# A change to a kernel

A Trainium2 kernel in raw Bass. Each change is traced through the code before it is run; then its result is given, and at the end why.

## The inputs

From the reference program:

~~~python
D_MODEL = 1024
BATCH = 1
SEQ = 256
DEPTH = 2
N_Q_HEADS = 8
N_KV_HEADS = 2
HEAD_DIM = 64
Q_GROUP = N_Q_HEADS // N_KV_HEADS
WINDOW = 128
BLOCK = 128
ROPE_THETA = 500000.0
ROT_DIM = HEAD_DIM // 4
ATTN_WIDTH = N_Q_HEADS * HEAD_DIM
KV_WIDTH = N_KV_HEADS * HEAD_DIM
NEG_INF = -1e30
CONV_WIDTH = D_MODEL // 2
CONV_K = 3
SSM_WIDTH = D_MODEL // 2
SSM_GROUP = 16
SSM_GROUPS = SSM_WIDTH // SSM_GROUP
SSM_STATE = 64
DT_MIN = 1e-3
DT_MAX = 1e-1
N_BRANCH = 3
GATE_WIDTH = N_BRANCH * D_MODEL
FFN_HIDDEN = -(-8 * D_MODEL // (3 * 256)) * 256
NORM_EPS = 1e-6
IN_SIZES = (ATTN_WIDTH, KV_WIDTH, KV_WIDTH, CONV_WIDTH, CONV_WIDTH, CONV_WIDTH, SSM_WIDTH, GATE_WIDTH)
IN_COLS = sum(IN_SIZES)
IN_SPLITS = tuple(int(v) for v in np.cumsum(IN_SIZES)[:-1])
EPS = 1e-6
CHUNK = 128
RET_HEADS = 4
RET_DK = 256
RET_DV = 512
RET_QK = RET_HEADS * RET_DK
RET_V = RET_HEADS * RET_DV
ROPE_BASE = 10000.0
SSD_INNER = 2 * D_MODEL
SSD_HEADDIM = 64
SSD_GROUPS = 4
SSD_STATE = 128
def setup_inputs(seed=0):
    out = dict(first_inputs(seed))
    for name, value in second_inputs(seed + 1).items():
        if name != "x":
            out[name + "_2"] = value
    return out
def setup_inputs(seed=0):
    import zlib
    import numpy as np
    out = dict(_drawn_inputs(seed))
    spreads = {}
    factors = {'b_gate': 5.222,
     'attn_sinks': 2.931,
     'ssm_a_re': 8.0,
     'ssm_b_re': 3.067,
     'ssm_b_im': 3.123,
     'ssm_c_re': 3.103,
     'ssm_c_im': 3.126,
     'conv_b_2': 2.879,
     'd_skip_2': 5.741,
     'ssd_norm_w_2': 3.835,
     'norm_ffn_w_2': 2.796,
     'final_norm_w_2': 2.89}
    for name, (base, spread) in spreads.items():
        noise = np.random.default_rng([zlib.crc32(name.encode()), seed]).standard_normal(out[name].shape)
        drawn = base * np.exp(spread * noise) if base else spread * noise
        out[name] = __import__('jax').numpy.asarray(drawn.astype(out[name].dtype))
    for name, factor in factors.items():
        out[name] = (out[name] * factor).astype(out[name].dtype)
    return out
~~~

## The kernel

This version passes the check below. Parts that the changes do not touch are left out, as marked.

~~~python
from contextlib import ExitStack
import concourse.bass as bass
from concourse import mybir
ALU = mybir.AluOpType
ACT = mybir.ActivationFunctionType
AX_X = mybir.AxisListType.X
F32 = mybir.dt.float32
F32R = mybir.dt.float32r
BF16 = mybir.dt.bfloat16
P = 128
T = 256
D = 1024
KD = D // P
DEPTH = 2
EPS = 1e-6
SLAB = 1024
RING = 4
AHEAD = 3
FF = 22
# ... lines 20 to 27 left out
PAIRS = 16
PC = 32
# ... lines 30 to 47 left out
for _name, _n in (("g_mix", KD), ("g_ffn", KD), ("b_gate", 24), ("conv_w", 3 * N1), ("d", N1),
                  ("sink", HEADS), ("a_re", PAIRS), ("a_im", PAIRS), ("log_dt", PAIRS),
                  ("b_re", PAIRS * PC), ("b_im", PAIRS * PC), ("c_re", PAIRS * PC), ("c_im", PAIRS * PC)):
# ... lines 51 to 147 left out
        23: (("scores", 0), ("scores", 1), ("mask", 0), ("scores", 2), ("mask", 1), ("mask", 2)),
        24: (("turn",),),
        25: (("scores", 3), ("mask", 3)),
        26: (("scores", 4), ("scores", 5)),
        27: (("mask", 4),),
        28: (("out_power", 0), ("scores", 6)),
        29: (("mask", 5), ("mask", 6)),
        30: (("scores", 7), ("out_power", 1), ("mask", 7)),
        31: (("maxima",),),
        32: (("out_power", 2), ("out_power", 3)),
        35: (("softmax",), ("normalize",), ("cx",), ("ssm_y",)),
        36: (("pt", 0), ("pt", 1), ("pt_copy", 0), ("pt_copy", 1)),
        37: (("pv", 0), ("pv", 1), ("pv_copy", 0)),
        38: (("pt", 2), ("pt", 3), ("pt_copy", 2), ("pt_copy", 3), ("pv", 2), ("pv", 3), ("pv_lo", 0), ("pv_lo", 1)),
        39: (("pv_copy", 1), ("pt", 4), ("pt", 5), ("pt_copy", 4), ("pt_copy", 5)),
        40: (("pv", 4), ("pv", 5), ("pv_copy", 2), ("pt", 6), ("pt", 7), ("pt_copy", 6), ("pt_copy", 7)),
        41: (("gelu",), ("gelu_lo",), ("pv_lo", 2)),
        43: (("pv_lo", 3),),
        44: (("pv", 6), ("pv", 7), ("pv_copy", 3)),
    },
)
def tasks1(n):
    return [t for i in range(FI0) for t in (("slab", i),) + ORDER1[n].get(i, ())]
def tasks2():
    after = {0: ("mean",), 1: ("roots",), 2: ("tok",), 3: ("h", 0), 4: ("h", 1), 5: ("h", 2), 6: ("h", 3), 7: ("lows",),
             8: ("plain",), 9: ("moved",), 10: ("dt",), 11: ("dt_copy",), 12: ("dt_rows",), 13: ("softplus",)}
    out = []
    for i in range(X20):
        out.append(("slab", i))
        if i in after:
            out.append(after[i])
        if i == 4:
            out.append(("values", 0))
        if i == 13:
            out.append(("dt_act",))
    ret = {}
    for h in range(RH):
        for n, step in ((1, "ret_s"), (3, "ret_y"), (4, "ret_a"), (6, "ret_m")):
            ret[6 * h + n] = (step, h)
    for n in range(XB):
        out.append(("slab", X20 + n))
        if n in ret:
            out.append(ret[n])
        if n == 19:
            out.append(("ret_rs", 0, 3))
    for b in range(NI):
        out.append(("slab", GR20 + b))
        if b == 0:
            out.append(ret[XB])
        if b == 2:
            out.append(("ret_rs", 3, 4))
        if b == 3:
            out.append(("dt_sums",))
        if b % 2:
            out.append(("xdt", b // 2))
    after = {}
    for b in range(NI):
        i = RO_S + 3 * (b // 2) + b % 2
        after.setdefault(i, []).extend([("sums", b)] if b % 2 == 0 else [])
        after.setdefault(i + 1, []).extend([("sums", b + 1)] if b % 2 == 0 else [])
        after.setdefault(i, []).append(("pair", b))
        after.setdefault(i + 1 + b % 2, []).extend([("pair_y", b), ("z_mul", b)])
        after.setdefault(i + 2 + b % 2, []).append(("z_sq", b))
        if b % 4 == 3:
            after.setdefault(i + 3, []).append(("z_a", b // 4))
            after.setdefault(i + (6 if b < NI - 1 else 5), []).append(("z_m", b // 4))
            after.setdefault(i + (7 if b < NI - 1 else 6), []).append(("z_rs", b // 4))
    for g in range(SG):
        after.setdefault(Z20 + 3 + 3 * g, []).append(("cb", g))
    for j, i in enumerate(Z_SLOTS):
        after.setdefault(i, []).append(("z_norm", j))
    for j, i in reversed(list(enumerate(Z_SLOTS))):
        after.setdefault(i + 1, []).insert(0, ("z_cast", j))
    after.setdefault(Z_SLOTS[-1] + 1, []).append(("z_low", NI - 1))
    for i in range(Z20, FI_S2):
        out += [("slab", i)] + after.get(i, [])
    return out
P_N = max(P1_N, P2_N)
P_FIRST = 2 * KD
C1_FIRST = C1["rope_c"][0]
# ... lines 228 to 245 stand in the diff
        work_at = top[0]
        work = place("work", [P, KD, T])
        norm_at = top[0]
        root = place("root", [P, T])
        rinv = place("rinv", [P, T])
        rtmp = place("rtmp", [P, T])
        zpad_at = top[0]
        zpad = place("zpad", [P, 8 + T])
        sel = place("sel", [P, SH], F32R)
        c1_at = top[0]
        c1 = place("c1", [P, C1_N])
        p_at = top[0]
        p1 = place("p1", [P, P_N])
        fac = place("fac", [P, 2 * STEP, PAIRS])
# ... lines 260 to 273 stand in the diff
        vrow = in_arena("vrow", 33792, [P, 2, P])
        prob = in_arena("prob", 34816, [P, HEADS, TRI])
        zs = in_arena("zs", 47104, [P, 2, PAIRS, CH])
        tm = in_arena("tm", 55296, [P, 2, PAIRS * CH])
        xst = in_arena("xst", 63488, [P, 2, PAIRS, CH])
        cab = in_arena("cab", 71680, [P, 2, PAIRS, PC])
        turn = in_arena("turn", 75776, [P, 2, PAIRS, CH])
        decay = in_arena("decay", 83968, [P, PAIRS, CH])
        probt = in_arena("probt", 88064, [P, 2, TRI])
        vt = in_arena("vt", 88064, [P, T])
        o_hi = in_arena("o_hi", 91136, [P, N1, T], F32R)
        o_lo = in_arena("o_lo", 95232, [P, N1, T], F32R)
        ccx = in_arena("ccx", 99328, [P, 2, T])
        cy = in_arena("cy", 101376, [P, 2, T])
        branch = in_arena("branch", 75776, [P, 2, 2 * T])
        cv_hi = in_arena("cv_hi", 103424, [P, N1, T], F32R)
        cv_lo = in_arena("cv_lo", 107520, [P, N1, T], F32R)
        ysg = in_arena("ysg", 55296, [P, N1, T])
        ys_hi = in_arena("ys_hi", 59392, [P, N1, T], F32R)
        ys_lo = in_arena("ys_lo", 47104, [P, N1, T], F32R)
        glu = in_arena("glu", 51200, [P, 2, 2 * T])
        yv = in_arena("yv", 34816, [P, N1, T])
        yv_hi = in_arena("yv_hi", 38912, [P, N1, T], F32R)
        yv_lo = in_arena("yv_lo", 43008, [P, N1, T], F32R)
        bt = in_arena("bt", 55296, [P, 2, PAIRS, P])
        bs = [in_arena("bs_re", 16384, [P, PAIRS, STEP, PC]), in_arena("bs_im", 91136, [P, PAIRS, STEP, PC])]
        lag = in_arena("lag", 91136, [P, PAIRS, STEP, PC])
        ce = [in_arena("ce_re", 47104, [P, PAIRS, STEP, PC]), in_arena("ce_im", 75776, [P, PAIRS, STEP, PC])]
        u4 = place("u4", [P, N1, 4, CH], at=work_at)
        ptmp = in_arena("ptmp", 45056, [P, 2, PAIRS * PC])
        tiny = in_arena("tiny", 49152, [P, 32, PAIRS])
        sqm = in_arena("sqm", 88064, [P, KD, T])
        r1 = in_arena("r1", 96256, [P, T])
        m2 = in_arena("m2", 97280, [P, T])
        soft = place("soft", [P, 10, 2, HEADS], at=work_at + 4096)
        qt = in_arena("qt", 0, [P, 2 * RH, T])
        kt = in_arena("kt", 8192, [P, 2 * RH, T])
        vr = in_arena("vr", 16384, [P, 2, NI * P])
        r_hi = in_arena("r_hi", 0, [P, NI, T], F32R)
        r_lo = in_arena("r_lo", 16384, [P, NI, T], F32R)
        sgs = in_arena("sgs", 16384, [P, KD, T])
        m_hi = in_arena("m_hi", 0, [P, KD, T], F32R)
        m_lo = in_arena("m_lo", 8192, [P, KD, T], F32R)
        rp = in_arena("rp", 32768, [P, 2, TRI])
        rdec = in_arena("rdec", 35840, [P, RH, TRI])
        lseg = in_arena("lseg", 41984, [P, 2, TRI])
        xs = in_arena("xs", 45056, [P, NI, T])
        xdt = in_arena("xdt", 61440, [P, 2, NI * P])
        sq2 = in_arena("sq2", 61440, [P, 4, T])
        sqz = in_arena("sqz", 35840, [P, 4, T])
        s_hi = in_arena("s_hi", 61440, [P, NI, T], F32R)
        yr = in_arena("yr", 77824, [P, NI, T])
        s_lo = in_arena("s_lo", 77824, [P, NI, T], F32R)
        zq = in_arena("zq", 32768, [P, T])
        mt = in_arena("mt", 94208, [P, 2, TRI])
        wdt_hi = in_arena("wdt_hi", 94208, [P, KD, SH], F32R)
        wdt_lo = in_arena("wdt_lo", 95232, [P, KD, SH], F32R)
        cv = in_arena("cv", 97280, [P, 2, T])
        sums = in_arena("sums", 97280, [P, TRI], F32R)
        dth = in_arena("dth", 99328, [P, T])
        ms = in_arena("ms", 99328, [P, 4, T])
        rr = in_arena("rr", 103424, [P, 4, T])
        sg = in_arena("sg", 107520, [P, 2, T])
        pr = in_arena("pr", 109568, [P, 2, T])
        dts = place("dts", [P, 12, 2, SH], at=norm_at)
        bc = place("bc", [P, 2, SG, T], at=work_at)
        c2 = place("c2", [P, C2_N], at=c1_at + 4 * C1["rope_c"][0])
        p2 = p1
        cbm = place("cbm", [P, SG, TRI], at=p_at + 4 * P2_N)
        above_at = c1_at + 4 * (C1["rope_c"][0] + C2_N)
        above = place("above", [P, P], BF16, at=above_at)
        unit = place("unit", [P, P], BF16, at=above_at + 2 * P)
        assert P2_N + SG * TRI <= P1_N and C2_N + P <= C1_N - C1["rope_c"][0]
        def par1(name, a=0, b=None):
            lo, hi = P1[name]
            return p1[:, lo + a:hi if b is None else lo + b]
        def par2(name, a=0, b=None):
            lo, hi = P2[name]
            return p2[:, lo + a:hi if b is None else lo + b]
        def con1(name):
            return c1[:, C1[name][0]:C1[name][1]]
        def con2(name):
            return c2[:, C2[name][0]:C2[name][1]]
        acc = [ctx.enter_context(nc.psum_tensor(f"acc{i}", [P, 512], F32)) for i in range(4)]
        mid = [ctx.enter_context(nc.psum_tensor(f"mid{i}", [P, 512], F32)) for i in range(4)]
        def sem(name):
            return ctx.enter_context(nc.semaphore(name))
        landed = [sem(f"landed{i}") for i in range(RING)]
        hi_done = sem("hi_done")
        lo_v = sem("lo_v")
        used = sem("used")
        out = [sem(f"out{i}") for i in range(4)]
        consts = sem("consts")
        tables_in = sem("tables_in")
        gains_in = sem("gains_in")
        x_in = [sem(f"x_in{j}") for j in range(2)]
        start_hi = sem("start_hi")
        start_lo = sem("start_lo")
        v_sum = sem("v_sum")
        sum_ok = sem("sum_ok")
        v_gain2 = sem("v_gain2")
        sqm_ok = sem("sqm_ok")
        v_sumb = sem("v_sumb")
        sumb_ok = sem("sumb_ok")
        meanb_ok = sem("meanb_ok")
        v_m2 = sem("v_m2")
        logb_ok = sem("logb_ok")
        rootb_ok = sem("rootb_ok")
        v_normb = sem("v_normb")
        pe_tok = sem("pe_tok")
        a_tok = sem("a_tok")
        consts2 = sem("consts2")
        decays = sem("decays")
        params = sem("params")
# ... lines 388 to 486 left out
        class Layer:
            def __init__(self, second, n):
# ... lines 489 to 493 left out
                self.ffn = n * FF + (DEPTH * FF if second else 0)
        def wait_used(eng, at, i):
            eng.wait_ge(used, at.slab + (i + 1 + RING))
# ... lines 497 to 510 left out
        def _(sp):
# ... lines 512 to 518 left out
            for slot in range(2, RING):
# ... lines 520 to 522 left out
            with sp.Fori(1, TOTAL // RING + 1) as it:
                for slot in range(RING):
                    sp.wait_ge(lo_v, it * RING + (slot + 1 - RING))
                    load(it * RING + slot, slot)
# ... lines 527 to 531 left out
            for slot in range(RING):
                sp.wait_ge(landed[slot], 16 * (TOTAL // RING + 1))
# ... lines 534 to 537 left out
        def _(pe):
# ... lines 539 to 549 left out
            def products(at, i, dst, col, width, ks, hi, lo, first=True, last=True, need=None):
                slot = i % RING
                for j, k in enumerate(ks):
# ... lines 553 to 555 left out
                    wh, wl = w_hi[:, slot, a:a + P], w_lo[:, slot, a:a + P]
# ... lines 557 to 560 left out
            def slab_normed(at, i, t):
                weights_of(at, i)
                bank(at, t)
                slot, dst = i % RING, acc[t % 4][:, 0:T]
                for k in range(KD):
                    a = slice(k * P, k * P + P)
                    pe.wait_ge(hhi_ok, at.split * 4 + (k // 2 + 1))
                    mm(dst, w_hi[:, slot, a], h_hi[:, k, :], start=k == 0, stop=False)
                    mm(dst, w_lo[:, slot, a], h_hi[:, k, :], start=False, stop=False)
                for k in range(KD):
                    pe.wait_ge(h_ok, at.split * 4 + (k // 2 + 1))
                    last = mm(dst, w_hi[:, slot, k * P:k * P + P], h_lo[:, k, :], start=False, stop=k == KD - 1)
                last.then_inc(used, 1)
            def slab_raw(at, i, t, ready_hi, ready_lo):
                weights_of(at, i)
                bank(at, t)
                slot, dst = i % RING, acc[t % 4][:, 0:T]
                for k in range(KD):
                    a = slice(k * P, k * P + P)
                    pe.wait_ge(ready_hi, at.split * KD + (k + 1))
                    mm(dst, w_hi[:, slot, a], g_hi[:, k, :], start=k == 0, stop=False)
                    mm(dst, w_lo[:, slot, a], g_hi[:, k, :], start=False, stop=False)
                for k in range(KD):
                    pe.wait_ge(ready_lo, at.split * KD + (k + 1))
                    last = mm(dst, w_hi[:, slot, k * P:k * P + P], g_lo[:, k, :], start=False, stop=k == KD - 1)
# ... lines 586 to 590 left out
            def part_k4(at, i, t, ks, hi, lo, need=None):
                slot = i % RING
                for k in ks:
                    if need is not None:
                        need(k)
                    for b in range(2):
                        dst = acc[t % 4][:, b * T:(b + 1) * T]
                        a = k * 2 * P + b * P
                        wh, wl = w_hi[:, slot, a:a + P], w_lo[:, slot, a:a + P]
# ... lines 600 to 607 left out
            def mixed_slabs(at, i):
                for ks in ((0, 1, 2, 3), (4, 5), (6, 7)):
                    for n in range(3):
# ... lines 611 to 613 left out
                        slot, dst = (i + n) % RING, acc[(i + n) % 4][:, 0:T]
                        for k in ks:
                            pe.wait_ge(v_mlo, at.n * 4 + (k // 2 + 1))
                            wh, wl = w_hi[:, slot, k * P:(k + 1) * P], w_lo[:, slot, k * P:(k + 1) * P]
# ... lines 618 to 628 left out
            def slab_rows(at, i):
                c, j = divmod(i - V20, 4)
                weights_of(at, i)
                for r in range(2):
# ... lines 633 to 636 left out
                    for b in range(2):
                        k = 2 * j + b
                        wh = w_hi[:, i % RING, b * VCOLS:(b + 1) * VCOLS]
                        wl = w_lo[:, i % RING, b * VCOLS:(b + 1) * VCOLS]
# ... lines 641 to 643 left out
                        hh, hl = g_hi[:, k, r * P:(r + 1) * P], g_lo[:, k, r * P:(r + 1) * P]
# ... lines 645 to 648 left out
            def ffn(at, second):
                si, ti, so, to = ffn_layout(second)
                slab_raw(at, si, ti, gain_hi, gain_lo)
                for j in range(1, 4):
                    slab_k8(at, si + j, ti + j, None, g_hi, g_lo)
                    if j == 1:
                        mean(at, 1)
                with pe.Fori(1, FF // 2) as it:
                    now = Later(at, it, 4, 4)
                    for j in range(4):
                        slab_k8(now, si + j, ti + j, None, g_hi, g_lo)
                def act_ready(k):
                    pe.wait_ge(ff_lo, at.ffn + (k + 1))
                for n in range(KD):
                    slabs_long(at, so + 3 * n, to + n, 3, FF, f_hi, f_lo, act_ready if n == 0 else None)
# ... lines 664 to 679 left out
            def s5_lag(at):
# ... lines 681 to 683 left out
                for pair in range(PAIRS):
                    for i in range(STEP):
                        dst = mid[0][PC * i:PC * i + PC, pair * PC:(pair + 1) * PC]
                        mm(dst, bs[0][:, pair, i, :], cab[:, 0, pair, :], start=True, stop=False, tile_position=(0, PC * i))
                        last = mm(dst, bs[1][:, pair, i, :], cab[:, 1, pair, :], start=False, stop=True,
                                  tile_position=(0, PC * i))
                last.then_inc(pe_lag, 1)
            def s5_in(at, j):
# ... lines 692 to 697 left out
                for part in range(2):
                    for blk in range(N1):
                        cols = slice((part * N1 + blk) * CH, (part * N1 + blk + 1) * CH)
                        for c in range(4):
                            rows = slice(PC * c, PC * c + PC)
                            last = mm(mid[q][rows, cols], bt[:, part, 4 * blk + q, rows], u4[:, blk, q, :], start=True, stop=True,
                                      tile_position=(0, PC * c))
                last.then_inc(pe_bu, 1)
            def s5_out(at):
# ... lines 707 to 710 left out
                for blk in range(N1):
                    for j in range(STEP):
                        for q in range(4):
                            pair = blk * 4 + q
                            at_col = (blk % 2) * T + j * CH
                            dst = mid[2 + blk // 2][PC * q:PC * q + PC, at_col:at_col + CH]
                            mm(dst, lag[:, pair, j, :], u4[:, blk, q, :], start=True, stop=False, tile_position=(0, PC * q))
                            mm(dst, ce[0][:, pair, j, :], xst[:, 0, pair, :], start=False, stop=False, tile_position=(0, PC * q))
                            last = mm(dst, ce[1][:, pair, j, :], xst[:, 1, pair, :], start=False, stop=True,
                                      tile_position=(0, PC * q))
# ... lines 721 to 768 left out
            def first_slab(at, i):
                if i == 0:
                    slab_raw(at, i, i, start_hi, start_lo)
                elif i < K0:
                    slab_k8(at, i, i, None, g_hi, g_lo)
# ... lines 774 to 796 left out
            pe.sem_inc(used, RING)
# ... lines 798 to 1009 left out
        def _(act):
            def split(at, i):
                slot = i % RING
                act.wait_ge(landed[slot], (at.slab // RING + (i // RING + 1)) * 16)
                act.wait_ge(used, at.slab + (i + 1))
                nc.scalar.copy(w_hi[:, slot, :], w_raw[:, slot, :]).then_inc(hi_done, 1)
# ... lines 1016 to 1021 left out
            def gained(at, second, b):
                gain = (par2 if second else par1)("g_ffn", b, b + 1)
                wait_x(act, at, second, 1, b)
                nc.scalar.activation(g_hi[:, b, :], x[:, b, :], ACT.Identity, scale=gain).then_inc(gain_hi, 1)
# ... lines 1026 to 1045 left out
            def raw(gain, b):
                nc.scalar.activation(g_hi[:, b, :], x[:, b, :], ACT.Identity, scale=gain[:, b:b + 1]).then_inc(start_hi, 1)
# ... lines 1048 to 1055 left out
            def ffn(at, second):
# ... lines 1057 to 1064 left out
                def pair(now, first):
                    for b in range(2):
# ... lines 1067 to 1069 left out
                        nc.scalar.activation(f_act[:, b, :], f_act[:, b, :], ACT.Silu).then_inc(out[(ti + 2 * b) % 4], 1)
# ... lines 1071 to 1077 left out
                with act.Fori(1, FF // 2) as it:
# ... lines 1079 to 1104 left out
            def spread(at, q):
# ... lines 1106 to 1108 left out
                for j in range(STEP):
                    last = nc.scalar.copy(u4[PC * j:PC * j + PC, :, q, :], u[PC * q:PC * q + PC, :, j, :])
# ... lines 1111 to 1115 left out
            def lag_copy(at, j):
                act.wait_ge(v_lag, at.n + 1)
                for i in range(j + 1):
                    row = STEP - 1 - (j - i)
                    last = nc.scalar.copy(lag[PC * i:PC * i + PC, :, j, :],
                                          mid[0][PC * row:PC * row + PC, :].rearrange("p (a c) -> p a c", a=PAIRS))
# ... lines 1122 to 1374 left out
        def _(dve):
# ... lines 1376 to 1385 left out
            def split(at, i):
                slot = i % RING
                dve.wait_ge(hi_done, at.slab + (i + 1))
                tt(w_lo[:, slot, :], w_raw[:, slot, :], w_hi[:, slot, :].bitcast(F32), SUB).then_inc(lo_v, 1)
            def gained(at, second, b):
# ... lines 1391 to 1393 left out
                stt(g_lo[:, b, :], x[:, b, :], gain, g_hi[:, b, :].bitcast(F32), MUL, SUB).then_inc(gain_lo, 1)
# ... lines 1395 to 1411 left out
            def raw(split_n, gain, b):
                dve.wait_ge(start_hi, split_n * KD + (b + 1))
                stt(g_lo[:, b, :], x[:, b, :], gain[:, b:b + 1], g_hi[:, b, :].bitcast(F32), MUL, SUB).then_inc(start_lo, 1)
# ... lines 1415 to 1461 left out
            def ffn(at, second, own=None):
# ... lines 1463 to 1468 left out
                def pair(now, first):
                    for b in range(2):
# ... lines 1471 to 1475 left out
                        tt(f_act[:, b, :], acc[(t - 1) % 4][:, 0:T], rinv[:, :], MUL).then_inc(v_gate, 1)
# ... lines 1477 to 1480 left out
                        tt(f_prod[:, b, :], f_act[:, b, :], acc[t % 4][:, 0:T], MUL).then_inc(out[t % 4], 1)
                        wait_out(dve, now, t)
                        tt(f_prod[:, b, :], f_prod[:, b, :], rinv[:, :], MUL).then_inc(v_prod, 1)
# ... lines 1484 to 1486 left out
                        copy(f_hi[:, k, :], f_prod[:, b:b + 1, :]).then_inc(ff_hi, 1)
                        dve.wait_ge(ff_hi, now.ffn + (b + 1))
                        tt(f_lo[:, k, :], f_prod[:, b:b + 1, :], f_hi[:, k, :].bitcast(F32), SUB).then_inc(ff_lo, 1)
                pair(at, True)
                with dve.Fori(1, FF // 2) as it:
# ... lines 1492 to 1531 left out
            def prep_c(at, own):
# ... lines 1533 to 1592 left out
                f_re = tiny[:, 24, :].unsqueeze(2).to_broadcast([P, PAIRS, PC])
                f_im = tiny[:, 25, :].unsqueeze(2).to_broadcast([P, PAIRS, PC])
                t0 = ptmp[:, 0, 0:PAIRS * PC].rearrange("p (a c) -> p a c", a=PAIRS)
                t1 = ptmp[:, 1, 0:PAIRS * PC].rearrange("p (a c) -> p a c", a=PAIRS)
# ... lines 1597 to 1603 left out
            def double(at, own, k):
# ... lines 1605 to 1610 left out
                t0 = ptmp[:, 0, 0:PAIRS * n].rearrange("p (a c) -> p a c", a=PAIRS)
                t1 = ptmp[:, 1, 0:PAIRS * n].rearrange("p (a c) -> p a c", a=PAIRS)
# ... lines 1613 to 1620 left out
            def power(at, own, p):
# ... lines 1622 to 1624 left out
                l_re, l_im = (fac[:, 2 * (p - 1) + part, :].unsqueeze(2).to_broadcast([P, PAIRS, PC]) for part in range(2))
                b_re, b_im = (par1(name).rearrange("p (a c) -> p a c", a=PAIRS) for name in ("b_re", "b_im"))
                t0, t1 = (ptmp[:, part, :].rearrange("p (a c) -> p a c", a=PAIRS) for part in range(2))
# ... lines 1628 to 1638 left out
            def out_power(at, own, j):
                l_re, l_im = (fac[:, 2 * j + part, :].unsqueeze(2).to_broadcast([P, PAIRS, PC]) for part in range(2))
                c_re, c_im = cab[:, 0, :, :], cab[:, 1, :, :]
                t0, t1 = (tm[:, part, 0:PAIRS * PC].rearrange("p (a c) -> p a c", a=PAIRS) for part in range(2))
# ... lines 1643 to 2130 left out
def kernel(x, norm_mix, w_in, b_gate, attn_sinks, w_attn_o, conv_w, w_conv_o, ssm_a_re, ssm_a_im, ssm_b_re, ssm_b_im,
# ... lines 2132 to 2139 left out
    def blocks(w, width=P):
        k, n = w.shape
# ... lines 2142 to 2146 left out
    def slabs8(w):
        return blocks(w).reshape(-1, P, SLAB)
    def slabs4(w):
        return blocks(w, 2 * P).reshape(-1, P, SLAB)
    def row_slabs(w):
        k, n = w.shape
        return w.reshape(k // (2 * P), 2, P, n // VCOLS, VCOLS).transpose(3, 0, 2, 1, 4)
    def long_slabs(w):
        b = blocks(w)
        n, _, k, _ = b.shape
        m = -(-k // KD)
        full = np.zeros((n, P, m * KD, P), f32)
        full[:, :, :k] = b
        return full.reshape(n, P, m, SLAB).transpose(0, 2, 1, 3)
    head_order = np.arange(HEADS).reshape(2, HEADS // 2).T.reshape(-1)
    by_head = (head_order[:, None] * HD + np.arange(HD)).reshape(-1)
    stream = np.zeros((TOTAL + RING, P, SLAB), f32)
    p_d = np.zeros((2 * DEPTH, P, P_N), f32)
    at = 0
    def push(part):
        nonlocal at
        part = part.reshape(-1, P, SLAB)
        stream[at:at + len(part)] = part
        at += len(part)
    def interleave(*parts):
        parts = [p.reshape(p.shape[0], -1, P, SLAB) for p in parts]
        return np.concatenate(parts, axis=1)
    for n in range(DEPTH):
# ... lines 2175 to 2187 left out
        push(interleave(slabs8(fi[:, :FF * P]), slabs8(fi[:, FF * P:])))
# ... lines 2189 to 2203 left out
        for name, b in (("b_re", ssm_b_re), ("b_im", ssm_b_im)):
            b = arr(b)[n].reshape(PAIRS, 2, 64, 16)
            full = np.zeros((2, 64, PAIRS, 2, 16), f32)
            for a in range(2):
                full[a, :, :, a, :] = b[:, a].transpose(1, 0, 2)
            put(name, full.reshape(P, PAIRS * PC))
        for name, c in (("c_re", ssm_c_re), ("c_im", ssm_c_im)):
            c = arr(c)[n].reshape(PAIRS, 2, 16, 64)
            full = np.zeros((2, 64, PAIRS, 2, 16), f32)
            for a in range(2):
                full[a, :, :, a, :] = c[:, a].transpose(2, 0, 1)
            put(name, full.reshape(P, PAIRS * PC))
    for n in range(DEPTH):
# ... lines 2217 to 2229 left out
        push(interleave(slabs8(gu[:, :FF * P]), slabs8(gu[:, FF * P:])))
# ... lines 2231 to 2254 left out
    pos = np.arange(T, dtype=f32)
    half = ROT // 2
    inv = (f32(500000.0) ** (-np.arange(0, ROT, 2, dtype=f32) / f32(ROT))).astype(f32)
# ... lines 2258 to 2272 left out
    inv = (f32(10000.0) ** (-np.arange(P, dtype=f32) / f32(P))).astype(f32)
# ... lines 2274 to 2285 left out
    args = [nc.dram_tensor(name, a.shape, mybir.dt.from_np(a.dtype), kind="ExternalInput").ap() for name, a in ins.items()]
# ... lines 2287 to 2290 left out
~~~

## The check

Each version is built for the chip and then run in the instruction-level simulator with its race detector on. The run must end, and the outputs must be finite and agree with the reference within bounds. A version can fail by a data race, a semaphore race, a deadlock, NaN or inf, wrong values, a read of memory that it has not written, or a refusal by the build. The simulator fills memory that was never written with NaN and refuses most reads of bytes that still belong to an earlier tile.

## Change 1, to the kernel above

~~~diff
--- before.py
+++ after.py
@@ -228,18 +228,21 @@
 def hybrid_kernel(nc, weights, x_t, p_d, c1_d, c2_d, decay_d, out_t):
     with ExitStack() as ctx:
         top = [16512]
-        def place(name, shape, dtype=F32, at=None):
+        def place(name, shape, dtype=F32, at=None, pad=0):
+            full = list(shape)
+            full[-1] += pad
             n = 4
-            for v in shape[1:]:
+            for v in full[1:]:
                 n *= v
             if at is None:
                 at = top[0]
                 top[0] += -(-n // 32) * 32
             assert at + n <= nc.sbuf_usable_end, (name, at + n)
-            return nc.alloc_sbuf_tensor_at(name, shape, dtype, offset=at)
+            t = nc.alloc_sbuf_tensor_at(name, full, dtype, offset=at)
+            return t[:, :, 0:shape[-1]] if pad else t
         w_raw = place("w_raw", [P, RING, SLAB])
-        w_hi = place("w_hi", [P, RING, SLAB], F32R)
-        w_lo = place("w_lo", [P, RING, SLAB], F32R)
+        w_hi = place("w_hi", [P, RING, SLAB], F32R, pad=4)
+        w_lo = place("w_lo", [P, RING, SLAB], F32R, pad=4)
         x = place("x", [P, KD, T])
         h_hi = place("h_hi", [P, KD, T], F32R)
         h_lo = place("h_lo", [P, KD, T], F32R)
@@ -260,14 +263,14 @@
         gain2 = place("gain2", [P, KD])
         rtok = place("rtok", [P, 2])
         arena = top[0]
-        def in_arena(name, at, shape, dtype=F32):
-            return place(name, shape, dtype, arena + at)
-        f_hi = in_arena("f_hi", 0, [P, FF, T], F32R)
-        f_lo = in_arena("f_lo", 22528, [P, FF, T], F32R)
-        f_act = in_arena("f_act", 45056, [P, 2, T])
-        f_prod = in_arena("f_prod", 47104, [P, 2, T])
-        g_hi = in_arena("g_hi", 51200, [P, KD, T], F32R)
-        g_lo = in_arena("g_lo", 59392, [P, KD, T], F32R)
+        def in_arena(name, at, shape, dtype=F32, pad=0):
+            return place(name, shape, dtype, arena + at, pad)
+        f_hi = in_arena("f_hi", 0, [P, FF, T], F32R, pad=6)
+        f_lo = in_arena("f_lo", 23072, [P, FF, T], F32R, pad=6)
+        f_act = in_arena("f_act", 46144, [P, 2, T])
+        f_prod = in_arena("f_prod", 48192, [P, 2, T])
+        g_hi = in_arena("g_hi", 51200, [P, KD, T], F32R, pad=4)
+        g_lo = in_arena("g_lo", 59520, [P, KD, T], F32R, pad=4)
         gate = in_arena("gate", 0, [P, 24, T])
         u = in_arena("u", 24576, [P, N1, STEP, CH])
         qk = in_arena("qk", 28672, [P, 5, T])
~~~

### Trace

1. The hunks in order.
- `place` gains `pad`: the last dimension is allocated wider and a view of the original width is returned.
- `w_hi` and `w_lo` get rows of 1028 words.
- `in_arena` forwards `pad`.
- `f_hi` and `f_lo` get rows of 262 words, and `f_lo` moves 22528 to 23072.
- `f_act` moves 45056 to 46144 and `f_prod` 47104 to 48192.
- `g_hi` and `g_lo` get rows of 260 words, and `g_lo` moves 59392 to 59520.
No semaphore, wait, PSUM bank or instruction changes.

2. `place`: for `w_hi`, `full` is [128, 4, 1028], so n = 4·4·1028 = 16448 = 514·32 bytes. The view `t[:, :, 0:1024]` has three dimensions, and every padded tensor has three. Dim 0 still steps one whole row of the allocated tensor, which is what the Trainium skill's SBUF page asks of an engine operand. The row step inside a partition is an ordinary later dimension. `w_hi[:, slot, a:a + P]` gives 128 adjacent words. Slot 3 starts at 3·4112 = 12336 and ends at 16432, inside the tensor. Starts are multiples of 4. The operands are legal.

3. Does anything read the pad words? `split` writes `w_hi[:, slot, :]` through the 1024-wide view. The matmul slices end at word 1024. `slab_rows` uses the same view. `f_hi[:, k, :]` and `g_hi[:, b, :]` cover 256 words on both the write and the read side. Never-written words are never addressed, so NaN from padding is closed.

4. Space: the two weight tensors move everything behind them by 64 + 64 = 128 bytes. Tensors placed by `work_at`, `norm_at`, `c1_at`, `p_at` and `arena` move together. `C1_N` is left out, so the total cannot be formed, and the growth is small.

5. The new arena intervals:
- `f_hi`: 22·1048 = 23056, interval 0..23056.
- `f_lo`: 23072..46128.
- `f_act`: 46144..48192.
- `f_prod`: 48192..50240.
- `g_hi`: 8·1040 = 8320, interval 51200..59520.
- `g_lo`: 59520..67840.
The six do not overlap one another.

6. Other tenants, compared before and after. `g_hi` row 7 now holds 58480..59504, so it enters `ys_hi` (59392..63488), which it formerly only touched. `ys_hi` is an S5 output used ahead of the mixed projection; FFN's `gained` writes `g_hi` only after `wait_x` on the residual update. That is downstream of the mixed products, so dataflow orders the pair. `g_lo` grows by 256 bytes to 67840, inside `xst` (63488..71680) and `xdt`/`s_hi` (61440..77824), which it already overlapped. Nothing new is found there.

7. The gap that `f_lo` used to leave. Before, `f_lo` ended at 22528 + 22528 = 45056. `ptmp` is [P, 2, 512], 45056..49152, and `tiny` is [P, 32, 16], 49152..51200. Together they filled exactly the space between the end of `f_lo` and the start of `g_hi`. `ptmp` shared bytes only with `f_act` and `f_prod` among the FFN tensors, and `tiny` shared none.

8. After: `f_lo` row 21 starts at 23072 + 21·1048 = 45080 and its data ends at 46104. All of it lies inside `ptmp` half 0 (45056..47104). Row 20 ends at 44032 + 1024 = 45056 and stays outside. `f_prod` 48192..50240 enters `tiny` up to its row 16.

9. Who writes `ptmp`, and when? `prep_c(at, own)`, `double(at, own, k)` and `power(at, own, p)` on the vector queue take it as t0, t1. Is the preparation always at a layer's start, behind the last FFN read? Then the x update of block 7 would order it. Two printed facts speak against that: the vector engine's `def ffn(at, second, own=None)` takes the same optional `own` as the preparation functions, and `ORDER1[n]` gives each layer its own task list. Both fit the first stack's FFN of layer 0 carrying the S5 preparation for layer 1, with the second stack leaving `own` out. The call lines 1492 to 1531 are left out, so this placement is inferred.

10. Trace with that placement. `pair` runs for two f rows at `ti`, then `Fori(1, 11)` covers the rest, ending with row 21 of `f_lo`. The tensor engine then runs `for n in range(KD): slabs_long(..., FF, f_hi, f_lo, ...)`, which reads all 22 rows for n = 0, a middle n = 4 and n = 7. Its wait `pe.wait_ge(ff_lo, at.ffn + (k + 1))` orders writer before reader only. In the old layout the vector engine needed no reverse wait before using `ptmp`, since `ptmp` shared no bytes with `f_lo`.

11. In the new layout a write of t0 at `ptmp[:, 0, ...]` lands on 45080..46104 while block n's matmul still has to read `f_lo[:, 21, :]`. The waits the vector engine makes for earlier blocks' accumulators say nothing of later blocks; only block 7's completion would cover them. The engines are independent processors ordered by semaphores, as the Trainium skill's big-picture page says. No printed wait closes this reuse.

12. Could the preparation run before the pairs instead? `tiny` values would then have to survive the gate loop, and `f_prod` now writes `tiny` rows 0 to 16. If they are consumed before it, the pair is safe. If the preparation runs only in the next layer's slabs, it is safe as well. `f_act` and `f_prod` against each other are closed by the disjoint intervals of step 5.

13. Weighing: the padding, views and weight strides hold. The exposed place is `f_lo` row 21 under `ptmp`, written by the vector engine with no visible wait for the down projection's reads. The forecast is an unordered write against tensor-engine reads, reported by the race detector before any value is compared. The uncertainty is the unseen place of the preparation calls.

Verdict before the run: it fails with a data race (chance of passing: 30 in 100).

### Result

The version failed with a data race.

~~~text
RaceCondition: Single-core race (core 0)
WRITE(ptmp_106) without proper synchronization with prior op READ(f_lo_67) which is PE instruction #3430, but this WRITE is only synchronized with PE instructions through #3365.
Prior Instruction I-3134 :  PE Matmult out=[dt.float32@acc2_set:[[512, 128], [1, 256]]] in=[dt.float32r@f_lo_67_set+5502:[[5764, 128], [1, 256]], dt.float32r@w_hi_50_set+640:[[4112, 128], [1, 128]]] start_tensor_calc=False stop_tensor_calc=False tile_size=(128, 128) tile_position=(0, 0) 
Current Instruction I-20889 : DVE TensorTensor out=[dt.float32@ptmp_106_set:[[1024, 128], [1, 512]]] in=[dt.float32@p1_62_set+1648:[[2160, 128], [1, 512]], dt.float32@tiny_107_set+400:[[512, 128], [1, 16], [0, 32]]] op=AluOpType.mult 
~~~

## Trying a fix

Steps 8 and 11 found it: `f_lo` offset 5502 is 21·262, row 21; `tiny` offset 400 is row 25, `f_im` in `prep_c`; PE is known through #3365, not #3430. Both f tensors must end by 45056, and `f_prod` must leave `tiny` (step 8).

~~~diff
--- before.py
+++ after.py
@@ -246,5 +246,4 @@
         x = place("x", [P, KD, T])
         h_hi = place("h_hi", [P, KD, T], F32R)
-        h_lo = place("h_lo", [P, KD, T], F32R)
         work_at = top[0]
         work = place("work", [P, KD, T])
@@ -263,11 +262,12 @@
         gain2 = place("gain2", [P, KD])
         rtok = place("rtok", [P, 2])
+        h_lo = place("h_lo", [P, KD, T], F32R)
         arena = top[0]
         def in_arena(name, at, shape, dtype=F32, pad=0):
             return place(name, shape, dtype, arena + at, pad)
-        f_hi = in_arena("f_hi", 0, [P, FF, T], F32R, pad=6)
-        f_lo = in_arena("f_lo", 23072, [P, FF, T], F32R, pad=6)
-        f_act = in_arena("f_act", 46144, [P, 2, T])
-        f_prod = in_arena("f_prod", 48192, [P, 2, T])
+        f_hi = in_arena("f_hi", -1088, [P, FF, T], F32R, pad=6)
+        f_lo = in_arena("f_lo", 21984, [P, FF, T], F32R, pad=6)
+        f_act = in_arena("f_act", 45056, [P, 2, T])
+        f_prod = in_arena("f_prod", 47104, [P, 2, T])
         g_hi = in_arena("g_hi", 51200, [P, KD, T], F32R, pad=4)
         g_lo = in_arena("g_lo", 59520, [P, KD, T], F32R, pad=4)
~~~

`f_hi` takes -1088..21968 and `f_lo` 21984..45040, below `ptmp`; `f_prod` again ends where `tiny` begins. Moving `h_lo` keeps the space total. `f_hi` now borrows the last 1088 bytes of `h_lo`, likely idle in the FFN: its matmuls precede the FFN's, and the next `h` likely needs the whole residual. Risks are an unseen use of `h_lo` and the wider `g_hi` and `g_lo`; a pass is likely. Chance of passing: 80 in 100.

The patched version passed the check.

The pass confirms that clearing `ptmp` cures the fault; the patched version was not run on a chip. All padding stays, but `f_hi` now shares 1088 bytes with `h_lo`, whose idleness in the FFN rests on left-out lines; the race detector reported nothing there in this run. "must end by 45056" holds only while `ptmp` stays there and its writes do not wait for the down projection's reads. "`f_prod` must leave `tiny`" was shown by no run; that line was not tested alone.

## Why change 1 failed

Engines run in parallel, and unsynchronised access to the same memory is a real hazard, as the Trainium skill's big-picture page says. Before the change no such order was needed here, because `f_lo` ended exactly where `ptmp` began. The wait on `ff_lo` orders only writes before reads. On a chip the down projection could multiply overwritten words (not run).

The trace in hindsight. Steps 7 and 8 decided it, by comparing the old and new ends of `f_lo` with the unmoved `ptmp`; both hold. Step 6 is loose in one figure: `g_lo` itself grows by 128 bytes and starts 128 later, so its end rises by 256, from 67584 to 67840. Step 9 rested on left-out call lines; the message confirms that a preparation write comes without order against the down projection's reads, so neither safe placement in step 12 holds for that write. It does not show which layer is involved. Step 12's overlap of `f_prod` with `tiny` was never reported, and it is absent from the patched version, where `f_prod` ends at 49152, the start of `tiny`.

To carry over. When row padding lengthens or moves a buffer in a hand-placed arena, recompute its start and end in bytes against every other tenant, and see that each new overlap is ordered or removed, above all with one that used to begin exactly where it ended and that another engine writes with no wait on its readers.
